# A change to a kernel

A Trainium2 kernel in Tile. Each change is traced through the code before it is run; then its result is given, and at the end why.

## The inputs

From the reference program:

~~~python
D_MODEL = 1024
BATCH = 1
SEQ = 256
DEPTH = 2
GRID_W = 64
CTX_LEN = 256
D_MIX = D_MODEL
N_HEADS_MLA = 8
QK_NOPE_DIM = 64
QK_ROPE_DIM = 32
QK_HEAD_DIM = QK_NOPE_DIM + QK_ROPE_DIM
V_HEAD_DIM = 64
Q_LORA_RANK = 384
KV_LORA_RANK = 256
D_ATTN = N_HEADS_MLA * V_HEAD_DIM
D_CONV = D_MIX // 4
CONV_WIDTH = 31
D_POOL = D_MIX // 4
POOL_WINDOWS = (2, 4, 8, 16)
POOL_GROUP_DIM = D_POOL // len(POOL_WINDOWS)
ROPE_THETA = 10000.0
Q_BLOCK = 128
OFF_Q = 0
OFF_KV = OFF_Q + Q_LORA_RANK
OFF_KR = OFF_KV + KV_LORA_RANK
OFF_CONV = OFF_KR + QK_ROPE_DIM
OFF_POOL = OFF_CONV + 2 * D_CONV
D_IN = OFF_POOL + D_POOL
N_GROUPS = 4
EXPERTS_PER_GROUP = 8
N_EXPERTS = N_GROUPS * EXPERTS_PER_GROUP
TOP_K_IN_GROUP = 2
D_EXPERT = D_MODEL // 4
LN_EPS = 1e-5
RMS_EPS = 1e-6
DEEPNORM_ALPHA = (2 * DEPTH) ** 0.25
DEEPNORM_BETA = (8 * DEPTH) ** -0.25
kernel_name = "hymba_mla_conformer_pool_hmoe_diffusion_trunk"
~~~

The reference program's inputs, by name, type and shape:

~~~text
x: float32 [1, 256, 1024]
c: float32 [1, 1024]
ctx: float32 [1, 256, 1024]
c_ctx: float32 [1024]
w_ada: float32 [2, 1024, 6144]
b_ada: float32 [2, 6144]
w_in: float32 [2, 1024, 1440]
g_q: float32 [2, 384]
w_uq: float32 [2, 384, 768]
g_kv: float32 [2, 256]
w_ukv: float32 [2, 256, 1024]
conv_w: float32 [2, 31, 256]
conv_b: float32 [2, 256]
conv_ln_g: float32 [2, 256]
conv_ln_b: float32 [2, 256]
pool_w: float32 [2, 4, 64, 64]
pool_scale: float32 [2, 256]
w_out: float32 [2, 1024, 1024]
ln1_g: float32 [2, 1024]
ln1_b: float32 [2, 1024]
w_router_group: float32 [2, 1024, 4]
b_router_group: float32 [2, 4]
w_router_expert: float32 [2, 1024, 32]
b_router_expert: float32 [2, 32]
w_gate: float32 [2, 32, 1024, 256]
w_up: float32 [2, 32, 1024, 256]
w_down: float32 [2, 32, 256, 1024]
ln2_g: float32 [2, 1024]
ln2_b: float32 [2, 1024]
~~~

## The kernel

This version passes the check below. Parts that the changes do not touch are left out, as marked.

~~~python
import math
from contextlib import ExitStack, nullcontext
import concourse.bass as bass
import concourse.tile as tile
from concourse import mybir
from concourse.bass import ds
from concourse._compat import with_exitstack
FT = mybir.dt.float32
FR = mybir.dt.float32r
BF = mybir.dt.bfloat16
I32 = mybir.dt.int32
AF = mybir.ActivationFunctionType
OP = mybir.AluOpType
AX = mybir.AxisListType
D = 1024
L = 2
# ... lines 17 to 21 left out
ALPHA = (2 * L) ** 0.25
# ... lines 23 to 27 left out
PA = (0, 1)
VP = (5, 7, 9)
# ... lines 30 to 42 left out
def trunk(ctx: ExitStack, tc: tile.TileContext, a, out, dbg=None, cap=CAP):
    nc = tc.nc
    V, S, G, T = nc.vector, nc.scalar, nc.gpsimd, nc.tensor
    MP = bass.MemoryType.PSUM
    def dump(name, ap):
        if dbg is not None and name in dbg:
            nc.gpsimd.dma_start(dbg[name], ap)
    per = ctx.enter_context(tc.tile_pool(name="per", bufs=1))
# ... lines 51 to 56 left out
    def in_src(l, which=(0, 1, 2)):
        w = a["w_in"][l].rearrange("(p j) c -> p j c", j=8)
        for k in which:
            n, c0 = "agp"[k], (672, 928, 1184)[k]
# ... lines 61 to 75 left out
    def out_src(l):
        w = a["w_out"][l].rearrange("(b p) c -> p b c", p=128)
        for hf in range(2):
            for bb in (1, 0):
                plan.append((("out", l, hf, bb), w[:, 4 * bb:4 * bb + 4, 512 * hf:512 * hf + 512], (4, 512)))
# ... lines 81 to 86 left out
    def exp_src(l):
        def piece(nm, key, pick):
            plan.append(((nm,) + key, lambda: expert(nm, l, pick), (2, 1024)))
# ... lines 90 to 95 left out
        for i in range(E // 2):
# ... lines 97 to 101 left out
            elif i + 1 == E // 2:
                if AHEAD[l]:
                    pair("wd", i - 1)
                for hf in range(2):
                    n = CUT[l][hf]
                    plan.append((("wd", l, 2 * i + hf), lambda hf=hf, i=i, n=n: [
# ... lines 108 to 110 left out
            if l == L - 1 and i == VP[1]:
                picked("g0")
                picked("g1")
            if l == L - 1 and i == VP[2]:
                picked("wd")
    for l in range(L):
# ... lines 117 to 131 left out
        uq_src(l)
        for key in ((0, 3), (0, 4), (0, 5)) if l == 0 else ((1, 4),):
            ada_src(*key)
        out_src(l)
        for sec in (1, 0) if l == 0 else (5,):
            ada_src(1, sec)
        exp_src(l)
# ... lines 139 to 145 stand in the diff
        pump()
    def pump():
        while issued[0] < len(plan) and free:
            key, src, shp = plan[issued[0]]
            if key == ("ada", 0, 0, 0):
                nc.sync.dma_start(misc[:, 1536:2191], a["ppack"][0])
            if key == ("ada", 0, 2, 0):
# ... lines 153 to 155 left out
            if callable(src):
                src = src()
                for k, w in enumerate(src):
# ... lines 159 to 162 left out
            live[key] = v, t
            issued[0] += 1
    def get(key):
        return live[key][0]
    def done(key):
        t = live.pop(key)[1]
        if not any(t is r for r in retired):
            free.append(t)
# ... lines 171 to 175 left out
    x = per.tile([128, 4, D], FT, name="x")
# ... lines 177 to 182 left out
    for k in range(RING):
        slot(per.tile([128, 2048], FT, name=f"ring{k}"))
# ... lines 185 to 188 left out
    def small(l):
        nc.scalar.dma_start(rw, a["rpack"][l])
# ... lines 191 to 193 left out
        P = {"gq": pk[:, 0:3], "gkv": pk[:, 3:5], "prm": pk[:, 5:75].rearrange("p (b k) -> p b k", b=2),
# ... lines 195 to 198 left out
    G.iota(iot, pattern=[[1, 512]], base=1, channel_multiplier=0, allow_small_or_imprecise_dtypes=True)
    tokid = per.tile([128, 4], FT, name="tokid")
    G.iota(tokid, pattern=[[128, 4]], base=1, channel_multiplier=1, allow_small_or_imprecise_dtypes=True)
    ident = per.tile([128, 128], FT, name="ident")
    V.tensor_scalar(ident, iot[:, :128], tokid[:, 0:1], None, op0=OP.is_equal)
# ... lines 204 to 210 left out
    S.activation(sg, cv, AF.Tanh, scale=0.5)
    V.scalar_tensor_tensor(sg, sg, 1.0, cv, op0=OP.add, op1=OP.mult)
# ... lines 213 to 215 left out
    G.iota(d4, pattern=[[-1, 4]], base=4, channel_multiplier=0, allow_small_or_imprecise_dtypes=True)
    d8 = per.tile([128, 8], FT, name="d8")
    G.iota(d8, pattern=[[-1, 8]], base=8, channel_multiplier=0, allow_small_or_imprecise_dtypes=True)
    caps = per.tile([128, 7], FT, name="caps")
    G.iota(caps, pattern=[[cap, 7]], base=cap, channel_multiplier=0, allow_small_or_imprecise_dtypes=True)
# ... lines 221 to 224 left out
    def big(tag, shape, dt, name):
        return per.tile(shape, dt, tag=tag, name=name, bufs=2 if tag == "w" else 1)
    def blocks(tags, n, m, dt, name):
        out_ = []
        for tag in tags.split():
            k = min(n - len(out_), (2048 if tag[0] == "c" or tag[2] == "a" else 1024) // m)
            if k > 0:
                t = big(tag, [128, k, m], dt, name)
                out_ += [t[:, i, :] for i in range(k)]
        return out_
    B0, B1, C0, C1 = "b0a b0d b0b", "b1a b1d b1b", "c0a c0b", "c1a c1b"
# ... lines 236 to 239 left out
    def ada_mm(l, sec, ps, j0, j1):
        k = PLACE[sec][1]
        for jq in range(j0, j1):
            w = get(("ada", l, sec, jq))
            for jj in range(2):
                j = 2 * jq + jj
                for q in range(4):
                    T.matmul(ps[32 * q:32 * q + 32, :256], scw[:, j, 6 - 2 * k:38 - 2 * k],
                             w[:, jj, q * 256:q * 256 + 256], start=(j == 0), stop=(j == 7),
                             skip_group_check=True, tile_position=(0, 32 * q))
# ... lines 250 to 258 left out
        ps = psum()
        ada_mm(l, sec, ps, 0, 4)
        ada_add(l, sec, ps)
    def ada_scales(l, rows, e):
        A = misc[:, 1024:1280]
# ... lines 264 to 267 left out
    def ada_rows(l, rows):
        A = misc[:, 1024:1280]
# ... lines 270 to 272 left out
        V.tensor_tensor(B, B, raw[l, 1], op=OP.add)
# ... lines 274 to 282 left out
    def row_to_all(dst, src, r, q0, nq, eng=None):
        v = src.rearrange("(q r) c -> r q c", r=32)[r:r + 1, q0:q0 + nq]
        (eng or nc.sync).dma_start(dst.rearrange("p (q c) -> p q c", q=nq), v.to_broadcast([128, nq, 256]))
# ... lines 286 to 291 left out
    def opening(l, P):
        hw = halved(P)
        cA, cB = ada_channels(*ada_rows(l, P["rows"]))
# ... lines 295 to 300 left out
    def mixing(l, P, norm):
        nq = 4 if l == 0 else 2
        NQ = 128 * nq
        ns = nq // 2
        with ExitStack() as cs:
            sb = cs.enter_context(tc.tile_pool(name=f"A{l}", bufs=1, reuse_waits="tile"))
            pp = cs.enter_context(tc.tile_pool(name=f"PA{l}", bufs=8, space=MP, reuse_waits="tile"))
# ... lines 308 to 311 left out
            def t2(dt, n=512):
                return sb.tile([128, n], dt, tag="t2", name="t2", bufs=T2[l])
# ... lines 314 to 349 left out
            if l:
                hw, cA, cB = P["hw"], P["cA"], P["cB"]
            def tokens_T(s_):
                cols = slice(256 * s_, 256 * s_ + 256)
                for jp in range(4):
# ... lines 355 to 369 left out
                    hh, hl = (hTt[n][k][:, j:j + 2, cols] for n in range(2))
                    hv = hf.rearrange("p (j c) -> p j c", j=2)
                    S.activation(hh, hv, AF.Copy)
                    (G if TL[s_][jp] == "G" else V).tensor_tensor(hl, hv, hh.bitcast(FT), op=OP.subtract)
# ... lines 374 to 392 left out
            if l == 0:
# ... lines 394 to 407 left out
                cA = channels(A0)
# ... lines 409 to 425 left out
                def gated(b, bias, half_):
                    th, pb = t2(FT), t2(FT)
                    for s in range(2):
                        cols = slice(256 * s, 256 * s + 256)
# ... lines 430 to 436 left out
                for j in range(8):
                    for s in range(2):
                        cols = slice(256 * s, 256 * s + 256)
# ... lines 440 to 461 left out
                cB = channels(B0_)
# ... lines 463 to 478 left out
                            (V if XTU[j] == "V" else G).tensor_scalar(x_, x_, cA[:, j, s:s + 1], cB[:, j, s:s + 1],
                                                                      op0=OP.mult, op1=OP.add)
# ... lines 481 to 567 left out
            def lowrank(nm, toks, width, pss, n0=0, n1=4):
                for n in range(n0, n1):
                    hh, jq = divmod(n, 2)
# ... lines 571 to 680 left out
            def k_pair(hp):
                ps = psum()
                cols = slice(128 * hp, 128 * hp + 128)
# ... lines 684 to 691 left out
            def q_pair(hp):
                w = get(("uq", l, hp // 2))
                wh, wl = wsplit(w[:, :, 256 * (hp % 2):256 * (hp % 2) + 256], 768)
                for e in range(2):
                    ps = psum()
                    cols = slice(128 * e, 128 * e + 128)
# ... lines 698 to 760 left out
            PS, PN, PT = {}, {}, {}
# ... lines 762 to 782 left out
            def softmax(h):
# ... lines 784 to 786 left out
                for t in range(nq):
                    s_, w_ = (PS[h][t], PN[h][t]) if t < 2 else (
# ... lines 789 to 856 left out
            def bc_row(src, r, dst=None):
                tl = dst or [t2(FT) for _ in range(2)]
                for hf in range(2):
                    row_to_all(tl[hf], src, r, 2 * hf, 2)
# ... lines 861 to 866 left out
            def router(A_, B_):
                cA, cB = ada_channels(A_, B_)
                wb = sb.tile([128, ns, 8, 36], FT, tag="wb", name="wb")
                onesf = t2(FT)[:, :128]
                G.memset(onesf, 1.0)
                for s in range(ns):
# ... lines 873 to 875 left out
                    for k, (w_, c) in enumerate(((wb[:, s], cA), (sh, cB))):
# ... lines 877 to 880 left out
                    sm_ = sb.tile([128, 72], FT, tag=f"sums{s}", name="sums")
                    S.activation(sm_[:, :36], ps[:, :36], AF.Copy)
                    V.tensor_tensor(sm_[:, 36:], ps[:, 36:72], P["brb"], op=OP.add)
                    wrs.append(wb[:, s])
                    sums.append(sm_)
                return cA, cB
# ... lines 887 to 892 left out
            for h in range(H):
# ... lines 894 to 906 left out
                if h == 5:
                    A_, B_ = ada_rows(l, rows)
                    dA = to_dram(A_, "dA")
            with tc.issue_after(kept_sm[H - 1].ins):
                cA, cB = router(A_, B_)
            if l:
                lg_ = [bc_row(a["rpack"][l, :, 2, :], r) for r in (LN2PG, LN2PB)]
                slot(big("k2", [128, 2048], FT, "slot"))
                for c in ("c0", "c1"):
                    slot(big(c + "b", [128, 2048], FT, "slot"))
                for n, (t, hf) in enumerate([(t, hf) for hf in range(2) for t in range(nq)]):
                        e = G if RES[n] == "G" else V
# ... lines 919 to 924 stand in the diff
                for t_ in lg1_:
                    for h_ in t_:
                        S.activation(h_, h_, AF.Copy, scale=ALPHA)
            if ns == 2:
                dB = to_dram(B_, "dB")
                kt2 = big("k2", [128, 4, 512], FT, "kt2")
                ga = [bc_row(dA, SC2 + s, [kt2[:, 2 * s + k, :] for k in range(2)]) for s in range(ns)]
                be = [bc_row(dB, SC2 + s) for s in range(ns)]
            st = sb.tile([128, 4, 2, 6], FT, tag="st", name="st")
            lg = per.tile([128, 4, 36], FT, tag="lg", name="lg")
            mvs, hTs = [], {}
            todo = [(1, s_, j) for s_ in ((1, 0) if l == 0 else (5,)) for j in range(4)]
            held = {}
            def fill_ada(n):
                for _ in range(min(n, len(todo))):
                    l_, s_, j = todo.pop(0)
                    if j == 0:
                        held[s_] = psum()
                    ada_mm(l_, s_, held[s_], j, j + 1)
            def rows_T(t):
                hTs[t] = big(("b1d", "b1b")[t % 2], [128, D], FT, "hT")
                for c in range(2):
                    ps = psum()
                    for k in range(4):
                        T.transpose(ps[:, k * 128:(k + 1) * 128], x[:, t, 4 * c + k::8], ident)
# ... lines 950 to 952 left out
                    else:
                        S.activation(o, ps, AF.Copy)
            def logits(t):
                s_, (rstd, nmr) = t // 2, mvs[t]
                ps = psum()
                for j in range(8):
                    T.matmul(ps[:, :36], hTs[t][:, 128 * j:128 * j + 128], wrs[s_][:, j, :36], start=(j == 0), stop=(j == 7))
                if l == 0:
                    V.tensor_tensor(lg[:, t, :], ps[:, :36], sums[s_][:, 36:], op=OP.add)
                    return
                off = sb.tile([128, 36], FT, tag="off", name="off", bufs=2)
                V.scalar_tensor_tensor(off, sums[s_][:, :36], nmr, sums[s_][:, 36:], op0=OP.mult, op1=OP.add)
                V.scalar_tensor_tensor(lg[:, t, :], ps[:, :36], rstd, off, op0=OP.mult, op1=OP.add)
            def merge(t, hf):
                cols = slice(hf * 512, (hf + 1) * 512)
                o = ops[hf][t] if hf else t2(FT)
                V.tensor_tensor(o, ops[hf][t], gate[t // 2][hf], op=OP.mult)
                V.scalar_tensor_tensor(x[:, t, cols], x[:, t, cols], ALPHA, o, op0=OP.mult, op1=OP.add)
            def stats(t):
                V.bn_stats(st[:, t, 1, :], x[:, t, 512:])
                mv = sb.tile([128, 4], FT, tag="mv", name="mv", bufs=4)
                stats_chain(st[:, t], mv[:, 0:2], mv[:, 2:3], mv[:, 3:4])
                mvs.append((mv[:, 2:3], mv[:, 3:4]))
                S.activation(x[:, t, :], x[:, t, :], AF.Identity, bias=mv[:, 3:4], scale=mv[:, 2:3])
# ... lines 977 to 985 left out
            for t in range(nq):
# ... lines 987 to 990 left out
            if l:
                for k in range(2):
                    slot(big("w", [128, 2048], FT, "slot"))
            if l:
                behind(nq)
            else:
                for t in range(nq):
                    merge(t, 1)
                    stats(t)
                rows_T(0)
                for t in range(nq):
                    fill_ada(FILL[l][t])
                    if t + 1 < nq:
                        rows_T(t + 1)
# ... lines 1005 to 1030 stand in the diff
            V.tensor_tensor(ahead, iot[:, None, 0:8].to_broadcast([128, 8, 8]), iot[:, 0:8, None].to_broadcast([128, 8, 8]),
                            op=OP.is_lt)
            def rt(shape, nm):
                n = math.prod(shape)
                v = scr[:, so[0]:so[0] + n]
                so[0] += n
                if len(shape) == 2:
# ... lines 1038 to 1041 left out
            def keep_(shape, nm, dt=FT):
                return per.tile([128] + shape, dt, tag=f"r_{nm}", name=nm)
# ... lines 1044 to 1051 left out
            V.tensor_tensor(gs, gl, r1.to_broadcast([128, nb, 4]), op=OP.subtract)
# ... lines 1053 to 1077 left out
            for t in range(nb):
                T.matmul(ps[:, t * 32:(t + 1) * 32], upper, Mv[:, t, :], start=True, stop=(t == 0),
                         skip_group_check=True)
                for t_ in range(t):
                    T.matmul(ps[:, t * 32:(t + 1) * 32], ones, Mv[:, t_, :], start=False, stop=(t_ == t - 1),
                             skip_group_check=True)
            for t in range(nb):
                T.matmul(ps[:, 128:160], ones, Mv[:, t, :], start=(t == 0), stop=(t == nb - 1),
                         skip_group_check=True)
            pos = keep_([nb, 32], "pos")
            V.scalar_tensor_tensor(pos, ps[:, :nb * 32].rearrange("p (b e) -> p b e", b=nb), 1.0, Mv,
                                   op0=OP.add, op1=OP.mult)
            g_ = big("b1d", [128, nb, 4, 64], FR, "g")
            hot0 = V.tensor_tensor(g_, iot[:, None, None, :64].to_broadcast([128, nb, 4, 64]),
                                   pos[:, :, 0:4, None].to_broadcast([128, nb, 4, 64]), op=OP.is_equal)
            g_ = g_.rearrange("p b s k -> p b (s k)")
            cnt = keep_([32], "cnt")
            V.tensor_copy(cnt, ps[:, 128:160])
# ... lines 1096 to 1104 left out
            V.tensor_tensor(dm, m[1], m[0], op=OP.subtract)
# ... lines 1106 to 1116 left out
            C = keep_([nb, 4, 8], "C")
            G.tensor_tensor(C, g1b, c8[:, :, None, :].to_broadcast([128, nb, 4, 8]), op=OP.mult)
            info = keep_([nb, 16, 6], "info", FR)
            Cp = C.rearrange("p b g (i s) -> p b (g i) s", s=2)
            G.tensor_copy(info[:, :, :, 0], tokid[:, :nb, None].to_broadcast([128, nb, 16]))
            G.tensor_scalar(info[:, :, :, 5], tokid[:, :nb, None].to_broadcast([128, nb, 16]), -NONE - 1.0, None, op0=OP.add)
            G.tensor_copy(info[:, :, :, 1:3], Cp)
            last_info = G.tensor_tensor(info[:, :, :, 3:5], Cp, info[:, :, :, 1:3].bitcast(FT), op=OP.subtract)
            dump(f"C{l}", C.rearrange("p b g e -> p b (g e)"))
            dump(f"pos{l}", pos)
            fill_ada(8)
            with tc.issue_after(hot0.ins):
                for s_ in held:
                    ada_add(1, s_, held[s_])
            if l:
                dA = to_dram(ada_scales(l, rows, V), "dA")
                retired.extend(early)
                slot(cr[:, 0:2048])
                slot(misc[:, 0:2048])
            if l:
                with tc.issue_after(last_info.ins):
                    for t in range(nq):
                        for hf in range(2):
# ... lines 1140 to 1147 stand in the diff
        with ExitStack() as cs:
            sb = cs.enter_context(tc.tile_pool(name=f"M{l}", bufs=1, reuse_waits="tile"))
            pp = cs.enter_context(tc.tile_pool(name=f"PM{l}", bufs=1, space=MP, reuse_waits="tile"))
            def pbank(tag):
                return pp.tile([128, 512], FT, tag=tag, name=tag, bufs=2)
            def gu_bank():
                return pp.tile([128, 512], FT, tag="gu", name="gu", bufs=2)
            def rt(shape, nm, dt=FT):
                return sb.tile([128] + shape, dt, tag=f"r_{nm}", name=nm)
            if last:
                XTS = [big(b, [128, 4, 256], FT, "xt") for b in ("b0b", "b1b")]
            else:
                xt_ = big("w", [128, 8, 256], FT, "xt")
                XTS = [xt_[:, 0:4, :], xt_[:, 4:8, :]]
            GT, IW, XT, O, kept = {}, {}, {}, {}, {}
            if last:
                lnb = sb.tile([128, 2, 512], FT, tag="lnb", name="lnb")
            wv = sb.tile([128, 1, 1024], FT, tag="wv", name="wv") if last else big("b0a", [128, 1, 1024], FT, "wv")
            def onehot(posv, n, tag="g"):
                g = sb.tile([128, nb, n, 64], FR, tag=tag, name=tag, bufs=1)
# ... lines 1168 to 1174 stand in the diff
                own = key == "o"
                iw = sb.tile([128, 8], FT, tag="iwo" if own else "iw", name="iw", bufs=1 if own else 6)
# ... lines 1177 to 1189 stand in the diff
                ix = sb.tile([128, 1], I32, tag="ix", name="ix", bufs=2)
                V.tensor_scalar(ix, IW["o"][:, 5:6], NONE, None, op0=OP.add)
                G.indirect_dma_start(out=kept["xo"], out_offset=None, in_=h2d[:, :],
                                     in_offset=bass.IndirectOffsetOnAxis(ap=ix[0:64, 0:1], axis=0),
                                     bounds_check=128 * nb - 1, oob_is_err=False)
            def fetch(q):
                for k in range(2):
                    ix = sb.tile([128, 1], I32, tag="ix", name="ix", bufs=2)
                    V.tensor_scalar(ix, IW[2 * q + k][:, 5:6], NONE, None, op0=OP.add)
# ... lines 1199 to 1222 stand in the diff
                        j = 2 * part + jj
                        sc_, sh_ = (m[:, j, SC2:SC2 + 1] for m in mod)
                        if jj:
                            S.activation(o_[:, jj], i_[:, jj], AF.Identity, bias=sh_, scale=sc_)
                        else:
                            kept["x"] = V.tensor_scalar(o_[:, jj], i_[:, jj], sc_, sh_, op0=OP.mult, op1=OP.add)
                elif part % 2:
                    S.activation(o_, i_, AF.Copy)
                else:
                    V.tensor_copy(o_, i_)
            def half(gu, xt, o0, ws, h):
                for j in range(4 * h, 4 * h + 4):
                    for s in range(2):
                        T.matmul(gu[64 * s:64 * s + 64, :].rearrange("p (g c) -> p g c", g=2),
                                 xt[h][:, j % 4, o0 + 64 * s:o0 + 64 * s + 64],
                                 ws[s].rearrange("p g (j c) -> p g j c", j=4)[:, :, j % 4, :],
                                 start=(j == 0), stop=(j == 7), skip_group_check=True, tile_position=(0, 64 * s))
            def hidden(gu):
                th = sb.tile([128, 256], FT, tag="th", name="th", bufs=1)
                hd = sb.tile([128, 256], FT, tag="hd", name="hd", bufs=1)
                S.activation(th, gu[:, 0:256], AF.Tanh, scale=0.5)
                V.scalar_tensor_tensor(hd, th, 1.0, gu[:, 0:256], op0=OP.add, op1=OP.mult)
                kept["last"] = V.tensor_tensor(hd, hd, gu[:, 256:512], op=OP.mult)
                return hd
            def turn(hd):
                ps = pbank("y")
                for k in range(2):
                    T.transpose(ps[:, k * 128:k * 128 + 128], hd[:, k::2], ident)
                return ps[:, :256].rearrange("p (k c) -> p k c", k=2)
            def hid_T(hd, tag="ht"):
                ht = sb.tile([128, 512], FT, tag="g", name="ht", bufs=1)[:, :256] if tag == "g" else \
                    sb.tile([128, 256], FT, tag="ht", name="ht", bufs=1)
                ht = ht.rearrange("p (k c) -> p k c", k=2)
                S.activation(ht, turn(hd), AF.Copy)
                return ht
            def by_rows(*ws):
                return lambda s_, k, c, n: ws[s_][:, k, c:c + n]
            def by_cuts(*ws):
                return lambda s_, k, c, n: ws[c // 512][:, 2 * (c % 512 // n) + s_, k * n:k * n + n]
            def weighted(key, ps, oh, ol):
                w = IW[key][:, 6:7]
                S.activation(oh, ps, AF.Copy, scale=w)
                V.scalar_tensor_tensor(ol, ps, w, oh.bitcast(FT), op0=OP.mult, op1=OP.subtract)
            def down(key, ht, ws, oh, ol, cuts=(512, 512), tags=("d", "d")):
                for hf in range(2):
                    n = cuts[hf]
                    for c in range(512 * hf, 512 * hf + 512, n):
                        ps = pbank(tags[hf])
                        for k in range(2):
                            for s in range(2):
                                T.matmul(ps[64 * s:64 * s + 64, :n], ht[:, k, 64 * s:64 * s + 64],
                                         ws(s, k, c, n), start=(k == 0), stop=(k == 1),
                                         skip_group_check=True, tile_position=(0, 64 * s))
                        weighted(key, ps[:, :n], oh[:, c:c + n], ol[:, c:c + n])
            def scatter(t, items, gates, eng=G, halves=(0, 1), cuts=((0, 512),)):
                m = len(items)
                for hf, (c0, n) in [(hf, cut) for hf in halves for cut in cuts]:
                    cols = slice(hf * 512 + c0, hf * 512 + c0 + n)
                    ps = pbank("y")[:, :n]
                    for i, key in enumerate(items):
                        for k in range(2):
                            r, c = (slice(0, 128), cols) if key != "o" else (slice(64 * hf, 64 * hf + 64), slice(0, 512))
                            T.matmul(ps, GT[key][r, t * 128:(t + 1) * 128], O[key][k][r, c],
                                     start=(i == 0 and k == 0), stop=(i == m - 1 and k == 1))
                    tm = sb.tile([128, 512], FT, tag="tm", name="tm", bufs=3)[:, :n]
                    V.tensor_tensor(tm, ps, gates[t // 2][hf][:, c0:c0 + n], op=OP.mult)
                    eng.tensor_tensor(x[:, t, cols], x[:, t, cols], tm, op=OP.add)
            NP = E // 2
# ... lines 1291 to 1298 stand in the diff
                tl = [tl[:, k, :] for k in range(2)]
                for k, t_ in enumerate(tl):
                    row_to_all(t_, dA, G2 + k * (ns - 1), 2 * k * (2 - ns), n, nc.gpsimd if last else None)
                v = [t_[:, 512 * hf:512 * hf + 512] for t_ in tl for hf in range(ns)]
                return [v[2 * s_:2 * s_ + 2] for s_ in range(ns)]
            if last:
                g2 = gate2()
            else:
# ... lines 1307 to 1317 stand in the diff
            novf, novi = rt([1], "novf"), rt([1], "novi", I32)
            V.tensor_tensor(ov, cnt[:, :, None].to_broadcast(ov.shape), caps[:, None, :ov.shape[2]].to_broadcast(ov.shape),
                            op=OP.is_gt)
            V.tensor_reduce(novf, ov.rearrange("p a b -> p (a b)"), op=OP.add, axis=AX.X)
            V.tensor_copy(novi, novf)
            nov = nc.values_load(novi[0:1, 0:1], min_val=0, max_val=(256 * nb) // cap)
            rem, posr = rt([32], "rem"), rt([nb, 32], "posr")
            def left():
                V.tensor_scalar(rem, cnt, -float(cap), None, op0=OP.add)
                V.tensor_scalar(posr, pos, -float(cap), None, op0=OP.add)
            def number(ei):
                return nc.values_load(ei[0:1, 0:1], min_val=0, max_val=E - 1)
            def pick():
                e1, mx1, ei, d32 = rt([32], "e1"), rt([1], "mx1"), rt([1], "ei", I32), rt([32], "d32")
                V.tensor_scalar(d32, iot[:, 0:32], -1.0, 33.0, op0=OP.mult, op1=OP.add)
                V.tensor_reduce(mx1, rem, op=OP.max, axis=AX.X)
                V.tensor_scalar(e1, rem, mx1, None, op0=OP.is_equal)
                V.tensor_tensor(e1, e1, d32, op=OP.mult)
                V.tensor_reduce(mx1, e1, op=OP.max, axis=AX.X)
                V.tensor_scalar(e1, e1, mx1, None, op0=OP.is_equal)
                V.tensor_scalar(mx1, mx1, -1.0, 32.0, op0=OP.mult, op1=OP.add)
                V.tensor_copy(ei, mx1)
                return e1, ei
            def take(e1, own=""):
                eb = e1[:, None, :].to_broadcast([128, nb, 32])
                t32, pv2, w_ = rt([nb, 32], "t32"), rt([nb, 2], "pv2" + own), rt([nb, 1], "wt")
                inf = rt([nb, 6], "inf" + own, FR)
                V.tensor_tensor(t32, posr, eb, op=OP.mult)
                for k in range(2):
                    V.tensor_reduce(pv2[:, :, k], t32, op=OP.add, axis=AX.X)
                V.tensor_tensor(t32, C.rearrange("p b g e -> p b (g e)"), eb, op=OP.mult)
                V.tensor_reduce(w_[:, :, 0], t32, op=OP.add, axis=AX.X)
                for k in (0, 5):
                    V.tensor_scalar(inf[:, :, k], tokid[:, :nb], -NONE - 1.0 if k else 0.0, None, op0=OP.add)
                for k in (1, 2):
                    V.tensor_copy(inf[:, :, k:k + 1], w_)
                for k in (3, 4):
                    V.tensor_tensor(inf[:, :, k:k + 1], w_, inf[:, :, 1:2].bitcast(FT), op=OP.subtract)
# ... lines 1356 to 1365 stand in the diff
                        T.matmul(gu[64 * s:64 * s + 64, 0:256], XT["v"][h][:, j, :], w[:, s - ss[0], 256 * j:256 * j + 256],
                                 start=(h == 0 and j == 0), stop=(h == 1 and j == 3), skip_group_check=True,
                                 tile_position=(0, 64 * s))
            def pass_hidden(gu):
                hd = sb.tile([128, 256], FT, tag="xv", name="hd")
                S.activation(hd[:64], gu[:64, 0:256], AF.Tanh, scale=0.5)
                V.scalar_tensor_tensor(hd[:64], hd[:64], 1.0, gu[:64, 0:256], op0=OP.add, op1=OP.mult)
                S.activation(hd[64:], gu[64:, 0:256], AF.Copy)
                return hd
            def pass_T(hd):
                ps = turn(hd)
                ht = sb.tile([128, 2, 128], FT, tag="go", name="ht", bufs=1)
                S.activation(ht[:, :, 64:], ps[:, :, 64:], AF.Copy)
                V.tensor_tensor(ht[:, :, :64], ps[:, :, :64], ht[:, :, 64:], op=OP.mult)
                return ht
            def pass_down(ps, ht, wd, ks=(0, 1)):
                for k in ks:
                    for s in range(2):
                        T.matmul(ps[64 * s:64 * s + 64, :], ht[:, k, :64], wd[:, k - ks[0], 512 * s:512 * s + 512],
                                 start=(k == 0), stop=(k == 1), skip_group_check=True, tile_position=(0, 64 * s))
                return ps
            def pass_out(ps, oh, ol):
                weighted("o", ps, oh[:, 0:512], ol[:, 0:512])
                O["o"] = (oh, ol)
            def xv_rows():
                xv = sb.tile([128, 8, 64], FT, tag="xv", name="xv")
                XT["v"] = [xv[:, 0:4, :], xv[:, 4:8, :]]
            def further(n0):
# ... lines 1394 to 1417 stand in the diff
                            nc.gpsimd.dma_start(wv.rearrange("p a (j c) -> p (a j) c", c=src.shape[2]), src)
                            return wv
                        gu = gu_bank()
                        for h in range(2):
                            for s in range(2):
                                pass_half(gu, weights(f"g{h}", s), h, (s,))
# ... lines 1424 to 1428 left out
                        for t in range(nb):
                            scatter(t, ("o",), gates)
# ... lines 1431 to 1436 left out
            def pair_slots(q):
                for k in range(2):
                    slots(2 * q + k, g_, 128 * k, info[:, :, 2 * q + k, :])
            def pair_places(q):
                for k in range(2):
                    placed(2 * q + k)
            units = []
            def scatters(n):
                for _ in range(min(n, len(units))):
                    t, hf, keys = units.pop(0)
                    scatter(t, keys, g2, halves=(hf,))
            steps = {}
            def step(i, place, f):
                steps.setdefault((i, place), []).append(f)
# ... lines 1451 to 1453 left out
            def one_pass():
                def v_in():
                    pass_in(*taken)
                    fetch_v()
                def v_hidden():
# ... lines 1459 to 1462 left out
                    kept["hd"] = pass_hidden(gu)
                def v_T():
                    kept["ht"] = pass_T(kept["hd"])
                def v_out():
                    ps = pass_down(pbank("d"), kept["ht"], get(("wd", "v")))
                    pass_out(ps, ohs[(VP[2] + 1) % 3], ols[(VP[2] + 1) % 3])
                    done(("wd", "v"))
                step(VP[0], "end", v_in)
                step(VP[1], "end", v_hidden)
# ... lines 1472 to 1488 stand in the diff
            if last:
                with tc.issue_after(kept["x"].ins):
                    left()
                    e1_, ei_ = pick()
                extra.append(number(ei_))
                taken = take(e1_, "o")
            further(1 if last else 0)
# ... lines 1496 to 1513 stand in the diff
            fetch(1)
            g_ = hot(2)
            for i in range(NP):
                q, odd = divmod(i, 2)
                more = q + 1 < NP // 2
                if i == NP - 2 and not last:
                    retired.extend(more_)
                es = (2 * i, 2 * i + 1)
                gu = gu_next
                if i and (i + 1 < NP or not AHEAD[l]):
                    hd = hidden(part_half(gu, i, 1))
# ... lines 1525 to 1531 stand in the diff
                else:
                    scatters(2)
                run(i, "hidden")
                ht = hid_T(hd) if i + 1 < NP or not AHEAD[l] else ht_
                run(i, "turned")
                if i + 1 < NP:
                    gu_next = part_half(gu_bank(), i + 1, 0)
                    if i + 2 == NP and AHEAD[l]:
                        hd = hidden(part_half(gu_next, i + 1, 1))
                        scatters(8)
                        ht_ = hid_T(hd, "g")
                if odd:
                    scatters(nb // 2)
                    feed(3)
                    if q + 2 < NP // 2:
                        pair_slots(q + 2)
                        fetch(q + 2)
                        if q + 3 < NP // 2:
                            g_ = hot(q + 3)
# ... lines 1551 to 1558 left out
                if not odd:
                    scatters(2 * ns - 2)
                    feed(0, 1)
                    scatters(2 * ns - 2)
                elif more:
                    pair_places(q + 1)
                if i == 0 and not last:
                    residual()
                    g2 = gate2()
# ... lines 1568 to 1570 left out
                if i == NP // 2 and not last:
                    following.update(small(1))
                    with tc.issue_after(kept["last"].ins):
                        following.update(opening(1, following))
            order.close()
            if last:
                fw = big("w", [128, 2, D], FT, "fw")
                for k, r in enumerate((LN2G, LN2B)):
                    row_to_all(fw[:, k, :], a["rpack"][l, :, 2, :], r, 0, 4)
# ... lines 1580 to 1583 left out
            assert st.shape[2] == D // sn
            mv = per.tile([128, 4, 4], FT, tag="mvx", name="mvx")
            for u in TAIL[l]:
                t, c0, e = int(u[0]), int(u[1]) * sn, {"V": V, "G": G}[u[2]]
                hf = c0 // 512
                n = CUT[l][hf]
                scatter(t, (NP - 2, NP - 1), g2, eng=e, halves=(hf,), cuts=((c0 % 512, n),))
# ... lines 1591 to 1594 left out
            if last:
                for t in range(nb):
                    for hf in range(2):
                        cols = slice(hf * 512, (hf + 1) * 512)
# ... lines 1599 to 1615 left out
    for l in range(L):
        if dbg is not None and "stop" in dbg and dbg["stop"] <= 2 * l:
            return
        P = following if l else small(l)
# ... lines 1620 to 1722 left out
~~~

## The check

Each version is built for the chip and then run in the instruction-level simulator with its race detector on. The run must end, and the outputs must be finite and agree with the reference within bounds. A version can fail by a data race, a semaphore race, a deadlock, NaN or inf, wrong values, a read of memory that it has not written, or a refusal by the build. The simulator fills memory that was never written with NaN and refuses most reads of bytes that still belong to an earlier tile. Tile gives a tile its slot at its first write; tiles of one tag take their slots in the order in which the code first writes them, while other ready work may be reordered; a deadlock over slots is found when the kernel is built.

## Change 1, to the kernel above

~~~diff
--- before.py
+++ after.py
@@ -139,7 +139,7 @@
     if dbg is not None:
         import builtins
         builtins.PLAN = [p[0] for p in plan]
-    issued, live = [0], {}
+    issued, live, more_ = [0], {}, []
     free, retired, extra = [], [], []
     def slot(t):
         free.append(t)
@@ -919,6 +919,10 @@
                         xs = x[:, t, hf * 512:(hf + 1) * 512]
                         e.tensor_tensor(xs, xs, lg_[0][hf], op=OP.mult)
                         e.tensor_tensor(xs, xs, lg_[1][hf], op=OP.add)
+            else:
+                more_.extend(big(c, [128, 2048], FT, "slot") for c in ("c1a", "c1b"))
+                for t_ in more_:
+                    slot(t_)
             gate = [bc_row(dA, G1 + s) for s in range(ns)]
             if l:
                 lg1_ = [bc_row(a["rpack"][l, :, 2, :], r, [t_[:, :512], t_[:, 512:]]) for t_, r in zip(lg1t, (LN1G, LN1B))]
@@ -1005,26 +1009,29 @@
                     if t + 1 < nq:
                         logits(t)
             logits(nq - 1)
-            h2h, h2l = (blocks(b, nq, D, FR, "h2") for b in (C0, C1))
-            if ns == 2:
-                h2_ = blocks("b0d b0b b0a", nq, D, FT, "hn")
+            h2 = blocks("c0a c0b", nq, D, FT, "h2") if ns == 2 else [x[:, t, :] for t in range(nq)]
             h2d = dr.tile([128 * nq, D], FT, tag=f"h2d{l}", name="h2d")
-            def exact(t):
-                h2 = x[:, t, :]
+            if l:
+                XG = big("c0a", [128, 2, D], FT, "xg")
+                XG = [XG[:, k, :] for k in range(2)]
+            else:
+                XG = [big(b, [128, D], FT, "xg") for b in ("b0b", "b1b")]
+            def token_rows(t):
                 if ns == 2:
-                    h2 = h2_[t]
                     for hf in range(2):
                         cols = slice(hf * 512, (hf + 1) * 512)
-                        V.tensor_tensor(h2[:, cols], x[:, t, cols], ga[t // 2][hf], op=OP.mult)
-                        (G if t in PA else V).tensor_tensor(h2[:, cols], h2[:, cols], be[t // 2][hf], op=OP.add)
-                nc.scalar.dma_start(h2d[128 * t:128 * t + 128, :], h2)
-                hh, hl = (v[t].rearrange("p (j c) -> p j c", j=8) for v in (h2h, h2l))
-                h2 = h2.rearrange("p (c j) -> p j c", j=8)
-                S.activation(hh, h2, AF.Copy)
-                (G if t or l else V).tensor_tensor(hl, h2, hh.bitcast(FT), op=OP.subtract)
+                        V.tensor_tensor(h2[t][:, cols], x[:, t, cols], ga[t // 2][hf], op=OP.mult)
+                        (G if t in PA else V).tensor_tensor(h2[t][:, cols], h2[t][:, cols], be[t // 2][hf], op=OP.add)
+                nc.scalar.dma_start(h2d[128 * t:128 * t + 128, :], h2[t])
             fill_ada(FILL[l][-1])
             for t in range(nq):
-                exact(t)
+                token_rows(t)
+            for k in range(2):
+                G.memset(XG[k], 0.0)
+            if l == 0:
+                more_.extend(big(c, [128, 2048], FT, "slot") for c in ("c0a", "c0b"))
+                for t_ in more_[2:]:
+                    slot(t_)
             nb = nq
             scr, so = t2(FT), [0]
             ahead = sb.tile([128, 8, 8], FT, tag="ahead", name="ahead")
@@ -1140,8 +1147,8 @@
                             xs = x[:, t, hf * 512:(hf + 1) * 512]
                             G.tensor_tensor(xs, xs, lg1_[0][hf], op=OP.mult)
                             G.tensor_tensor(xs, xs, lg1_[1][hf], op=OP.add)
-        return h2h, h2l, h2d, (cA, cB), pos, cnt, C, info, dA, g_
-    def moe(l, h2h, h2l, h2d, mod, pos, cnt, C, info, dA, g_):
+        return XG, h2d, (cA, cB), pos, cnt, C, info, dA, g_
+    def moe(l, XG, h2d, mod, pos, cnt, C, info, dA, g_):
         last = l == L - 1
         nb = 4 if l == 0 else 2
         ns = nb // 2
@@ -1168,7 +1175,7 @@
                 V.tensor_tensor(g, iot[:, None, None, :64].to_broadcast([128, nb, n, 64]),
                                 posv[:, :, :, None].to_broadcast([128, nb, n, 64]), op=OP.is_equal)
                 return g.rearrange("p b s k -> p b (s k)")
-            def slots(key, g, c0, infov, gt=None):
+            def slots(key, g, c0, infov):
                 pi = pbank("y")
                 for t in range(nb):
                     T.matmul(pi[:, :6], g[:, t, c0:c0 + 128], infov[:, t, :], start=(t == 0), stop=(t == nb - 1))
@@ -1177,13 +1184,12 @@
                 S.activation(iw[:, :6], pi[:, :6], AF.Copy)
                 IW[key] = iw
                 if own:
-                    placed(key, gt)
-            def placed(key, gt=None):
+                    placed(key)
+            def placed(key):
                 own, iw = key == "o", IW[key]
                 V.tensor_tensor(iw[0:64, 6:7], iw[0:64, 1:2], iw[0:64, 3:4], op=OP.add)
                 V.tensor_tensor(iw[64:128, 6:7], iw[64:128, 2:3], iw[64:128, 4:5], op=OP.add)
-                if gt is None:
-                    gt = sb.tile([128, nb * 128], FR, tag="gto" if own else "gt", name="gt", bufs=1 if own else 4)
+                gt = sb.tile([128, nb * 128], FR, tag="gto" if own and last else "gt", name="gt", bufs=1 if own and last else 4)
                 V.tensor_scalar(gt, iot[:, :nb * 128], iw[:, 0:1], None, op0=OP.is_equal)
                 GT[key] = gt
             def fetch_v():
@@ -1199,24 +1205,18 @@
                     G.indirect_dma_start(out=XG[k], out_offset=None, in_=h2d[:, :],
                                          in_offset=bass.IndirectOffsetOnAxis(ap=ix[:, 0:1], axis=0),
                                          bounds_check=128 * nb - 1, oob_is_err=False)
-            def gather(key, g, n, part):
+            def gather(key, n, part):
                 if key != "v":
                     XT[key] = XTS
                 ps = pbank("x")
                 for jj in range(2):
                     j = 2 * part + jj
-                    if g is None and key == "v":
+                    if key == "v":
                         T.transpose(ps[:, 256 * jj:256 * jj + 64], kept["xo"][:, j::8], ident[0:64, 0:64])
                         continue
-                    if g is None:
-                        for k in range(2):
-                            o = 256 * jj + 128 * k
-                            T.transpose(ps[:, o:o + 128], XG[k][:, j::8], ident)
-                        continue
-                    for t in range(nb):
-                        for k, h2 in enumerate((h2h, h2l)):
-                            T.matmul(ps[:, jj * 256:jj * 256 + n], h2[t][:, 128 * j:128 * j + 128], g[:, t, :n],
-                                     start=(t == 0 and k == 0), stop=(t == nb - 1 and k == 1), skip_group_check=True)
+                    for k in range(2):
+                        o = 256 * jj + 128 * k
+                        T.transpose(ps[:, o:o + 128], XG[k][:, j::8], ident)
                 o_, i_ = XT[key][part // 2][:, 2 * (part % 2):2 * (part % 2) + 2, :n], ps.rearrange("p (j c) -> p j c", j=2)[:, :, :n]
                 if ns == 1:
                     for jj in range(2):
@@ -1291,8 +1291,8 @@
             def residual():
                 for t in range(nb):
                     xs = x[:, t, :]
-                    V.tensor_tensor(xs, xs, r_[0], op=OP.mult)
-                    V.tensor_tensor(xs, xs, r_[1], op=OP.add)
+                    V.scalar_tensor_tensor(xs, xs, ALPHA, r_[0], op0=OP.mult, op1=OP.mult)
+                    V.scalar_tensor_tensor(xs, r_[1], ALPHA, xs, op0=OP.mult, op1=OP.add)
             def gate2():
                 n = 2 * ns
                 tl = lnb if last else big("k2", [128, 2, D], FT, "lnb")
@@ -1307,11 +1307,10 @@
                 r_ = big("k2", [128, 2, D], FT, "lnb")
                 r_ = [r_[:, k, :] for k in range(2)]
                 for t_, r in zip(r_, (LN1G, LN1B)):
-                    row_to_all(t_, a["rpack"][l, :, 2, :], r, 0, 4, nc.scalar)
-                    S.activation(t_, t_, AF.Copy, scale=ALPHA)
+                    row_to_all(t_, a["rpack"][l, :, 2, :], r, 0, 4, nc.gpsimd)
             if not last:
-                more_ = [big("w", [128, 2048], FT, "slot")]
-                slot(more_[0])
+                more_.append(big("w", [128, 2048], FT, "slot"))
+                slot(more_[-1])
             def hot(q):
                 return onehot(pos[:, :, 4 * q:4 * q + 4], 4)
             ov = sb.tile([128, 32, (128 * nb) // cap - 1], FT, tag="xv", name="ov")
@@ -1356,10 +1355,8 @@
                 V.scalar_tensor_tensor(rem, e1, -float(cap), rem, op0=OP.mult, op1=OP.add)
                 V.scalar_tensor_tensor(posr, eb, -float(cap), posr, op0=OP.mult, op1=OP.add)
                 return pv2, inf
-            def pass_in(pv2, inf, gt=None):
-                go = onehot(pv2, 2, "go")
-                slots("o", go, 0, inf, gt)
-                return go
+            def pass_in(pv2, inf):
+                slots("o", onehot(pv2, 2, "go"), 0, inf)
             def pass_half(gu, w, h, ss=(0, 1)):
                 for j in range(4):
                     for s in ss:
@@ -1394,24 +1391,25 @@
                 with tc.If(nov > n0):
                     oh, ol = (big(b, [128, D], FR, "ov") for b in ("b0d", "b1d"))
                     if n0:
-                        gates, gt = g2, None
+                        gates = g2
                     else:
-                        gt = big("b1a", [128, nb * 128], FR, "gv")
                         left()
                         residual()
-                        V.memset(r_[0], 1.0)
+                        V.memset(r_[0], 1.0 / ALPHA)
                         V.memset(r_[1], 0.0)
-                        gates = [big(b, [128, 1024], FT, "gv") for b in ("b0b", "b1b")]
+                        gates = big("b1a", [128, 2, 1024], FT, "gv")
+                        gates = [gates[:, s_, :] for s_ in range(ns)]
                         for s_, g in enumerate(gates):
                             row_to_all(g, dA, G2 + s_, 0, 4)
                         gates = [[g[:, 512 * hf:512 * hf + 512] for hf in range(2)] for g in gates]
                     with tc.For_i(0, nov - n0, 1):
                         e1, ei = pick()
                         ev = number(ei)
-                        go = pass_in(*take(e1), gt)
+                        pass_in(*take(e1))
+                        fetch_v()
                         xv_rows()
                         for part in range(4):
-                            gather("v", go, 64, part)
+                            gather("v", 64, part)
                         def weights(nm, k):
                             src = expert(nm, l, lambda w_: w_[ds(ev, 1)])
                             src = src[k] if len(src) == 2 else src[0][:, k:k + 1]
@@ -1472,17 +1470,21 @@
                 step(VP[2], "hidden", v_T)
                 step(VP[2], "end", v_out)
                 for k in range(4):
-                    step(VP[0] + 1 + k // 2, ("hidden", "turned")[k % 2], lambda k=k: gather("v", None, 64, k))
+                    step(VP[0] + 1 + k // 2, ("hidden", "turned")[k % 2], lambda k=k: gather("v", 64, k))
                     step(VP[2] + 1, ("hidden", "turned")[k % 2],
                          lambda k=k: scatter(k // 2, ("o",), g2, halves=(k % 2,)))
             order = ExitStack()
             order.enter_context(tc.manual_schedule(engines={mybir.EngineType.PE}))
+            pair_slots(0)
+            fetch(0)
+            pair_places(0)
             for part in range(4):
-                gather(0, g_, 256, part)
+                gather(0, 256, part)
                 if part == 1:
                     gu_next = part_half(gu_bank(), 0, 0)
-            pair_slots(0)
-            pair_places(0)
+            kept["xo"] = big("c1a", [128, D], FT, "xo")[0:64, :] if last else XG[0][0:64, :]
+            if last:
+                G.memset(kept["xo"], 0.0)
             g_ = hot(1)
             hd = hidden(part_half(gu_next, 0, 1))
             order.close()
@@ -1496,18 +1498,6 @@
             if last:
                 xv_rows()
                 one_pass()
-            if last:
-                XG = big("c0a", [128, 2, D], FT, "xg")
-                XG = [XG[:, k, :] for k in range(2)]
-                kept["xo"] = big("c1a", [128, D], FT, "xo")[0:64, :]
-                G.memset(kept["xo"], 0.0)
-            else:
-                XG = [big(b, [128, D], FT, "xg") for b in ("b0b", "b1b")]
-                more_ += [big(c, [128, 2048], FT, "slot") for c in ("c0a", "c0b", "c1a", "c1b")]
-                for t_ in more_[1:]:
-                    slot(t_)
-            for k in range(2):
-                G.memset(XG[k], 0.0)
             ohs, ols = (blocks(b, 3, D, FR, "O") for b in ("b0d b0a", "b1d b1a"))
             order.enter_context(tc.manual_schedule(engines={mybir.EngineType.PE}))
             pair_slots(1)
@@ -1525,7 +1515,7 @@
                 def feed(*parts):
                     if more:
                         for part in parts:
-                            gather(q + 1, None, 256, part)
+                            gather(q + 1, 256, part)
                 if more and odd:
                     feed(2)
                     scatters(2 - ns)
~~~

### Trace

1. Hunks in order.
- `more_` becomes a list of the whole trunk.
- Layer 0 mixing adds `c1a`, `c1b` to the weight ring before `gate`.
- `h2h`/`h2l` go. `h2` is in `c0a c0b` (layer 0) or `x` itself (layer 1). `XG` is made in mixing, in `b0b`/`b1b` or `c0a`, and memset. Layer 0 then gives `c0a`, `c0b` to the ring.
- `moe` takes `XG`. `placed` gives layer 0's own one-hot the `gt` tag (4 buffers).
- `gather` only transposes. `residual` applies ALPHA itself. `r_` loads from the gpsimd queue.
- `pass_in` loses `gt`. In `further`, `gates` moves to `b1a` and `fetch_v()` is added.
- Item 0 is now fetched by `fetch(0)`. `kept["xo"]` is made beside it. The late `XG` block goes.

2. Names. Does `more_` resolve in both functions? Mixing and moe only call `.extend` and `.append`; both the rebinding `more_ = [big("w"...` and the `more_ +=` are gone, so it stays the outer list. `more_[2:]` picks the two `c0` tiles and `slot(more_[-1])` the `w` tile. The list passed to `retired.extend(more_)` has the same five kinds of tile as before.

3. Shapes of `h2`. For layer 0, `blocks("c0a c0b", 4, 1024, ...)` gives 2048 // 1024 = 2 views per tag, so t = 0, 1 are in `c0a` and t = 2, 3 in `c0b`. All halves are written by `V.tensor_tensor(h2[t][:, cols], ...)` before `nc.scalar.dma_start(h2d[...], h2[t])` reads them. The ring tiles in the same tags are first written after, so they wait for those four DMAs to release the blocks. Layer 1 stores `x`, and the later `G.tensor_tensor(xs, xs, lg1_...)` on `x` is a tracked write after read.

4. `XG` in layer 0: does `b1b` still hold `hT`? `rows_T` uses `b1d` for t = 0, 2 and `b1b` for t = 1, 3; `logits(nq - 1)` is the last reader and precedes the memset. `b0b` formerly took part of `h2_`, in this same phase, so its earlier tenant was already due to leave. Both views are fully zeroed by `G.memset(XG[k], 0.0)`, on SBUF, legal for that engine.

5. Item 0. `pair_slots(0)` multiplies `g_` by `info` and writes `iw[:, :6]` for keys 0 and 1. `fetch(0)` reads `IW[0][:, 5:6]` and `IW[1][:, 5:6]`, so the writer comes first. A filled slot gives tokid - NONE - 1, then + NONE = tokid - 1, a row from 0. An empty slot gives NONE, which the bounds check skips, and the row keeps zero. The transposes put XG[0] in columns 0 to 127 and XG[1] in 128 to 255 of each half, as `half` expects with o0 0 and 128. The old hi+lo product reconstructed the same fp32 rows.

6. PE order under `manual_schedule`: slots matmuls, then transposes, whose chain is ACT copy, VectorE `ix`, indirect DMA. None of these needs a later PE instruction. Two `y` banks serve keys 0 and 1. `pair_places` is VectorE only. The chain is acyclic.

7. A middle trip: `fetch(1)` overwrites XG after `gather(0, 256, 3)` and, in layer 0, after the `If`. Out-of-range slots keep older rows, which are finite. Their weight `iw[:, 6:7]` is 0 and `iw[:, 0:1]` is 0 while `iot` starts at 1, so nothing is scattered from them. The last trip, pair 7, obeys the same rule.

8. The overflow loop in layer 0. `fetch_v` needs `kept["xo"]`: set to `XG[0][0:64, :]` before `further`. `take` fills `inf[:, :, 5]` with tokid - NONE - 1, so `ix` is right for 64 rows. `gather("v", 64, part)` transposes [64, 128] with `ident[0:64, 0:64]` into 64 columns on 128 partitions, and exactly `[:, :, :64]` is read. `h2d` holds the modulated rows there, which matches the unmodulated copy branch. Overwriting XG[0] is ordered after item 0's transposes.

9. Slots of `gt`: keys 0 and 1 take two of four, the loop's own takes a third and the loop's scatters release it. Pair 1 then finds two free ones. Is there a cycle with the scatter units? Pair 0's scatters do not need pair 1's one-hots, so even a late release only delays a VectorE write.

10. `gates` in `b1a`: [128, 2, 1024] fp32 is 2048 elements, what `blocks` allots to a tag with `a`. Each `g[:, s_, :]` is 1024 wide, as `row_to_all` with nq = 4 wants. `ov` uses `b0d`/`b1d`, `wv` `b0a`; no overlap. `ols` in `b1d b1a` is written after the `If`.

11. `residual`: (x * ALPHA) * r0, then r1 * ALPHA + that: equal to the old scaled rows. With overflow the first call does it and the second uses r0 = 1 / ALPHA, r1 = 0, which leaves x up to rounding. The gpsimd broadcast is an uncast DMA; the Trainium skill keeps only transposes off that queue.

12. Layer 1: `XG` is `c0a` [128, 2, 1024]; `kept["xo"]` is `c1a`, memset before `fetch_v`. `kept["x"]` is set in the `ns == 1` branch for `jj` = 0 before `issue_after` uses it. `pass_in(*taken)` passes two values. `c0b` and `c1b` are ring slots there, separate tags.

13. The ring. Does giving `c1a`/`c1b` away before `gate` block anyone? The earlier tenant's release comes from reads already in the code, and the old `h2l` was the next printed tenant of those tags. No later printed line of layer 0's mixing opens a `c1` tile. Lines 977 to 985 are left out.

14. A remaining question: the physical order of slots in `free` changes (c1, c0, w in place of w, c0, c1), so different weight pieces lie in the `c` tiles at `i == NP - 2`. If one holds a layer-1 piece whose read depends on layer 1 writing its own tile in that tag, the build would find a cycle. RING and the plan lines are left out, so this stays undecided; the retire point itself is unchanged.

15. Weighing: every new read has an earlier writer, shapes fit, and arithmetic is preserved. The riskiest new access is `fetch_v` into `XG[0]` inside the loop, closed by the full memset and zero weights of empty slots. The forecast is a pass, with a slot deadlock as the chief remaining risk.

Verdict before the run: it passes the check (chance of passing: 69 in 100).

### Result

The version passed the check. It also gave the right result on a Trainium2 chip.

## Why change 1 passed

A near version deadlocked:

~~~text
DeadlockException: Deadlock detected!
Tile info_5973 (needed by I-5974, InstTensorCopy from kernel.py::1128) is waiting for a slot of tag 'r_info' of pool 'per' (bufs=1); all of that tag's slots are held by info_2275.
Tile c1a_4412 (needed by I-4415, InstMemset from kernel.py::349) is waiting for a slot of tag 'c1a' (without tag= or offset=, a tile's tag is its name) of pool 'per' (bufs=1); all of that tag's slots are held by slot_1760.
Tile g_2636 (needed by I-2637, InstTensorTensor from kernel.py::1175) is waiting for a slot of tag 'g' (without tag= or offset=, a tile's tag is its name) of pool 'M0' (bufs=1); all of that tag's slots are held by g_2390.
[cut]
~~~

From that version to this one (the hunks that bear on the fault; 3 others are left out):

~~~diff
--- before.py
+++ after.py
@@ -1185,11 +1185,10 @@
                 IW[key] = iw
                 if own:
-                    placed(key, gt)
-            def placed(key, gt=None):
+                    placed(key)
+            def placed(key):
                 own, iw = key == "o", IW[key]
                 V.tensor_tensor(iw[0:64, 6:7], iw[0:64, 1:2], iw[0:64, 3:4], op=OP.add)
                 V.tensor_tensor(iw[64:128, 6:7], iw[64:128, 2:3], iw[64:128, 4:5], op=OP.add)
-                if gt is None:
-                    gt = sb.tile([128, nb * 128], FR, tag="gto" if own else "gt", name="gt", bufs=1 if own else 4)
+                gt = sb.tile([128, nb * 128], FR, tag="gto" if own and last else "gt", name="gt", bufs=1 if own and last else 4)
                 V.tensor_scalar(gt, iot[:, :nb * 128], iw[:, 0:1], None, op0=OP.is_equal)
                 GT[key] = gt
@@ -1393,12 +1392,12 @@
                     oh, ol = (big(b, [128, D], FR, "ov") for b in ("b0d", "b1d"))
                     if n0:
-                        gates, gt = g2, None
+                        gates = g2
                     else:
-                        gt = big("b1a", [128, nb * 128], FR, "gv")
                         left()
                         residual()
                         V.memset(r_[0], 1.0 / ALPHA)
                         V.memset(r_[1], 0.0)
-                        gates = [big(b, [128, 1024], FT, "gv") for b in ("b0b", "b1b")]
+                        gates = big("b1a", [128, 2, 1024], FT, "gv")
+                        gates = [gates[:, s_, :] for s_ in range(ns)]
                         for s_, g in enumerate(gates):
                             row_to_all(g, dA, G2 + s_, 0, 4)
~~~

The easiest place to break is the overflow block in `further(0)`. In layer 0, `XG` now occupies `b0b` and `b1b` (`XG = [big(b, [128, D], FT, "xg") for b in ("b0b", "b1b")]`). It stays in use after that block, because `fetch(1)` and the later fetches write it and `gather` transposes it.

Both tags have one buffer, so a tile opened there inside the block would wait for a release that only instructions after the block can give. The line that avoids this is `gates = big("b1a", [128, 2, 1024], FT, "gv")`. The block's own `gt` used to hold `b1a`; it now takes one of the four `gt` buffers. `ols` reuses `b1a` only after the block.

The near version opened `gates` in `b0b` and `b1b`. Its printed message names neither tag, and the rest is cut. Its third line fits, though: `g_2636`, likely `hot(2)`, waits for `g_2390`, likely `hot(1)`, whose reader `pair_slots(1)` follows the block. The `r_info` and `c1a` waits are likely layer 1 work stalled behind it.

The rule comes from the code, and the printed lines of the message are consistent with it: a tag's slot must be releasable by work that does not lie behind the waiting block.

The trace in hindsight. The forecast was right. Step 10 came nearest the deciding line: it placed `gates` in `b1a` and compared it with `ov`, `wv` and `ols`. It did not say that `XG` holds `b0b` and `b1b` across the block. Step 15 took `fetch_v` into `XG[0]` as the riskiest access, a data question, and kept a slot deadlock only as the remaining risk; the near version shows that deadlock was the real danger.

Steps 13 and 14 rested on left-out lines, as they said; step 9 also could not see how `units` is filled. The build's pass settles the slot-order doubt of step 14, the `c1` handover of step 13 and the `gt` count of step 9 for this plan.

To carry over. When a change makes a single-buffer tile live across a conditional block, list every tile opened inside that block by tag, and check that none needs a slot whose holder is still used after the block.
